# A change to a kernel

A Trainium2 kernel in raw Bass. Each change is traced through the code before it is run; then its result is given, and at the end why.

## The inputs

From the reference program:

~~~python
D_MODEL = 1024
BATCH = 1
SEQ = 512
DEPTH = 1
DEC_BATCH = 8
DEC_SEQ = 1
PAST_LEN = 1024
PAGE_SIZE = 128
POOL_WIDTH = 256
POOL_WINDOWS = (2, 4, 8, 16)
POOL_GROUPS = len(POOL_WINDOWS)
POOL_GROUP_DIM = POOL_WIDTH // POOL_GROUPS
POOL_BUF = max(POOL_WINDOWS) - 1
ATTN_HEADS = 6
HEAD_DIM = 64
ATTN_WIDTH = ATTN_HEADS * HEAD_DIM
DILATED = ((128, 1), (512, 4), (2048, 16))
ATTN_REACH = max(w for w, _ in DILATED)
ATTN_BLOCK = 128
CONV_WIDTH = D_MODEL - POOL_WIDTH - ATTN_WIDTH
CONV_KERNEL = 31
CONV_BUF = CONV_KERNEL - 1
MIX_WIDTH = POOL_WIDTH + ATTN_WIDTH + CONV_WIDTH
IN_PROJ_WIDTH = POOL_WIDTH + 3 * ATTN_WIDTH + 2 * CONV_WIDTH
N_EXPERTS = 32
TOP_K = 4
D_EXPERT = D_MODEL
SWIGLU_ALPHA = 1.702
SWIGLU_LIMIT = 7.0
MOE_BLOCK = 128
DEEPNORM_ALPHA = (2 * DEPTH) ** 0.25
DEEPNORM_BETA = (8 * DEPTH) ** -0.25
LN_EPS = 1e-5
kernel_name = "hymba_pool_dilated_conformer_moe_step"
~~~

The reference program's inputs, by name, type and shape:

~~~text
x_prompt: float32 [1, 512, 1024]
x_sample: float32 [8, 1, 1024]
state_pool: float32 [1, 8, 15, 256]
state_conv: float32 [1, 8, 30, 384]
cache_attn_k: float32 [1, 8, 1024, 6, 64]
cache_attn_v: float32 [1, 8, 1024, 6, 64]
w_in: float32 [1, 1024, 2176]
pool_w: float32 [1, 4, 64, 64]
pool_scale: float32 [1, 256]
conv_w: float32 [1, 31, 384]
conv_b: float32 [1, 384]
conv_ln_g: float32 [1, 384]
conv_ln_b: float32 [1, 384]
w_o: float32 [1, 1024, 1024]
ln1_g: float32 [1, 1024]
ln1_b: float32 [1, 1024]
router_w: float32 [1, 1024, 32]
router_b: float32 [1, 32]
expert_w_in: float32 [1, 32, 1024, 2048]
expert_b_in: float32 [1, 32, 2048]
expert_w_out: float32 [1, 32, 1024, 1024]
expert_b_out: float32 [1, 32, 1024]
ln2_g: float32 [1, 1024]
ln2_b: float32 [1, 1024]
~~~

## The kernel

This version passes the check below. Parts that the changes do not touch are left out, as marked.

~~~python
import math
from contextlib import ExitStack
import numpy as np
import concourse.bass as bass
from concourse import mybir
F32 = mybir.dt.float32
BF16 = mybir.dt.bfloat16
F16 = mybir.dt.float16
I32 = mybir.dt.int32
U32 = mybir.dt.uint32
ALU = mybir.AluOpType
ACT = mybir.ActivationFunctionType
AX = mybir.AxisListType
P = 128
D = 1024
KT = D // P
SEQ = 512
NS = 8
R = SEQ + NS
HALF = R // 2
NT = SEQ // P
POOLW, ATTW, CONVW = 256, 384, 384
# ... lines 23 to 30 left out
NE, TOPK = 32, 4
FF = 1024
FT = FF // P
ALPHA_N = 2.0 ** 0.25
EPS = 1e-5
SW_ALPHA, SW_LIMIT = 1.702, 7.0
MASKED = -1e30
FEW = P // 2
GS = 32
NQ = 4
QC = D // NQ
JG = 5
JR = JG * GS
MAXR = -(-R // GS)
# ... lines 45 to 53 stand in the diff
def _columns(widths):
    at, out = 0, {}
    for name, w in widths:
        out[name] = (at, at + w)
        at += w
    return out, at
CONST, NCONST = _columns([
    ("ident", P), ("tri", P), ("ones", P), ("mean", P), ("invw", 2), ("cnt", 2 * PBUF), ("wmask", 2 * PBUF),
    ("spread", NH * NS), ("headof", NH), ("sbias", 2 * P + 1), ("gather", NS),
    ("diag", NH * NS), ("quarter", 1), ("part", NT + 1), ("tile0", NT + 1), ("exp", NE),
    ("over", MAXN), ("job", 1), ("step", MAXR - 1), ("id32", GS), ("tie", NE), ("tie1", 1), ("place", NE)])
# ... lines 65 to 76 left out
def constants():
# ... lines 78 to 84 left out
    put("tri", (p[:, None] < p[None, :]))
# ... lines 86 to 97 left out
    put("gather", b[:, None] == np.arange(NS))
    hb = np.arange(NH * NS)
    put("diag", (h[:, None] == hb // NS) & (b[:, None] == hb % NS))
    put("quarter", p[:, None] // GS)
    put("part", np.tile(NQ * p[:, None], (1, NT + 1)))
    put("tile0", np.tile(NQ * P * np.arange(NT + 1), (P, 1)))
    put("exp", np.tile(np.arange(NE), (P, 1)))
    put("over", np.tile(JR * np.arange(MAXN), (P, 1)))
    put("job", p[:, None])
    put("step", np.tile(GS * np.arange(1, MAXR), (P, 1)))
# ... lines 108 to 111 left out
    put("id32", (p[:, None] % GS == np.arange(GS)) & (p[:, None] < 3 * NE))
    return c
def empty_lists():
    return np.tile(np.array([NQ * PAD0, 0.0], np.float32), (GS, NE * MAXQ, 1))
# ... lines 116 to 125 left out
class Chain:
    def __init__(self, eng, sem, base=0):
        self.eng, self.sem, self.base, self.n = eng, sem, base, 0
    def mark(self, ins):
        self.n += 1
        ins.then_inc(self.sem, 1)
        return self.n
    def wait(self, n=None):
        self.eng.wait_ge(self.sem, self.base + (self.n if n is None else n))
    def do(self, ins):
        self.mark(ins)
        self.wait()
def layer(nc, xT, x_prompt, x_sample, pool_prefix, conv_prefix, state_pool, state_conv, cache_k, cache_v,
# ... lines 139 to 141 left out
    x1_dram = nc.dram_tensor("x1_rows", [R, D], F32).ap()
    acc_dram = nc.dram_tensor("acc_rows", [R, D], F32).ap()
    lists_dram = nc.dram_tensor("list_rows", [GS, NE * MAXQ, 2], F32).ap()
    with ExitStack() as outer:
        def keep(name, shape, dt=F32):
            return outer.enter_context(nc.sbuf_tensor(name, shape, dt))
        def sem(name):
            return outer.enter_context(nc.semaphore(name))
        ring = keep("ring", [P, UNITS, 2048])
# ... lines 151 to 157 stand in the diff
            return cst[0:rows, lo:hi]
        unit_in = [sem(f"unit_in{u}") for u in range(UNITS)]
        lists_in = sem("lists_in")
        def load_unit(eng, e, j):
            src = e_in[bass.ds(e, 1), j] if j < KT else e_out[bass.ds(e, 1), j - KT]
            eng.dma_start(ring[:, j], src.rearrange("o p n -> p (o n)")).then_inc(unit_in[j], 16)
        first_block(nc, locals())
        moe_block(nc, locals())
def first_block(nc, o):
    xT, x_prompt, x_sample, w_in, w_o, cache_k, cache_v, state_pool, state_conv = (
        o[k] for k in "xT x_prompt x_sample w_in w_o cache_k cache_v state_pool state_conv".split())
    ring, lists, lists_in, jobs, count, brow, C, load_unit = (
        o[k] for k in "ring lists lists_in jobs count brow C load_unit".split())
    x1_dram, acc_dram, lists_dram = o["x1_dram"], o["acc_dram"], o["lists_dram"]
    flat = ring[:, :, :].rearrange("p c n -> p (c n)")
    win = flat[:, 0:KT * PROJ]
    ATTN_IN = POOLW + 3 * ATTW
    wtile = win.rearrange("p (t k n) -> p t k n", k=KT, n=P)
    def tiles_of(lo, hi):
        first = (lo - ATTN_IN) // P if lo >= ATTN_IN else (2 * CONVW + lo) // P
        return slice(first, first + (hi - lo) // P)
# ... lines 179 to 183 left out
    assert pt0 <= KT * 2 * CONVW
    pt = flat[:, pt0:pt0 + 2 * NT * SEQ].rearrange("p (u j q) -> p u j q", u=2, j=NT)
    wo0 = pt0 + 2 * NT * SEQ
    wo = flat[:, wo0:wo0 + KT * D].rearrange("p (k n) -> p k n", k=KT)
    kc0 = 6 * 4096 - NS * 2 * ATTW
    assert wo0 + KT * D <= kc0 and KT * PROJ <= kc0
    kc = flat[:, kc0:].rearrange("p (b t f) -> p b t f", b=NS, t=2)
    vc = kc
    with ExitStack() as ctx:
        def sb(name, shape, dt=F32):
            return ctx.enter_context(nc.sbuf_tensor(name, shape, dt))
        def bsem(name):
            return ctx.enter_context(nc.semaphore(name))
        xt = sb("xt", [P, KT, R])
        late = xt[:, :, :].rearrange("p k r -> p (k r)")
        l1g, l1b = late[:, 0:D], late[:, D:2 * D]
        x1t = late[:, 2 * D:4 * D].rearrange("p (u k r) -> p u k r", u=2, k=KT)
        mix = sb("mix", [P, KT, R])
# ... lines 202 to 213 left out
        x1 = conv[:, 0:2 * D].rearrange("p (u n) -> p u n", u=2)
        bout = conv[0:NE, 2 * D:3 * D]
        accs = [conv[:, 3 * D:4 * D], qT[:, :, :].rearrange("p i r -> p (i r)")[:, 0:D]]
        xtok = sb("xtok", [P, 2, D])
        ktok = xtok[:, 0, 0:2 * ATTW].rearrange("p (u f) -> p u f", u=2)
        ksam, qsam = xtok[0:NS, 1, 0:ATTW], xtok[0:NS, 1, ATTW:2 * ATTW]
        chan = sb("chan_sb", [P, NCHAN])
        pw = sb("pw", [P, 2, P])
        ppre = sb("ppre", [P, 2, NS, PBUF])
        cpre = sb("cpre", [P, 3, NS, CBUF])
        rw = sb("rw", [P, KT, NE])
        rb = sb("rb", [1, NE])
        st = sb("st", [NS + CBUF, POOLW + CONVW])
        ssc = up[:, 1, 2 * P:2 * P + 2 * NH * NS].rearrange("p (t c) -> p t c", t=2)
# ... lines 228 to 234 stand in the diff
        beats = late[0:NE, 2 * D + 28 * NE:2 * D + 29 * NE]
        own = late[0:NE, 2 * D + 29 * NE:2 * D + 29 * NE + 4]
        jw = late[0:1, 2 * D + 30 * NE:2 * D + 30 * NE + NWORD]
        btok = xtok[:, :, :].rearrange("p u n -> p (u n)")
        col48 = sb("col48", [NH * NS, 8])
        ps48 = sb("ps48", [P, 2, NH * NS])
        dg48 = sb("dg48", [NH * NS, NH * NS])
        dnew = sb("dnew", [NS, NH, NS])
        sn = sb("sn", [NS, NH])
# ... lines 244 to 263 left out
        spots = sb("spots", [P, NT + 1, TOPK], I32)
# ... lines 265 to 273 left out
        bT = [ctx.enter_context(nc.psum_tensor(f"bT{i}", [P, 512], F32)) for i in range(2)]
# ... lines 275 to 322 left out
        g_ready = bsem("gates_ready")
# ... lines 324 to 335 left out
        fields_ready = bsem("fields_ready")
        fields_turned = bsem("fields_turned")
        dve = bsem("dve_chain")
# ... lines 339 to 352 left out
        def _(sp):
# ... lines 354 to 407 left out
            sp.dma_start(bout, o["e_bout"][0]).then_inc(ld["bout"], 16)
            stepped(sp, "pv2")
            sp.wait_ge(exp_done, nsteps)
            sp.wait_ge(normed, nsteps)
            for j in range(4):
                load_unit(sp, 0, j)
            stepped(sp, f"wo{NT}")
            for j in range(4, UNITS):
                load_unit(sp, 0, j)
# ... lines 417 to 424 stand in the diff
            nc.gpsimd.memset(u[:, :, 0:CBUF], 0.0).then_inc(zeroed, 1)
            nc.gpsimd.memset(up[:, :, 0:PBUF], 0.0).then_inc(zeroed, 1)
            nc.gpsimd.memset(memb[:, :, :], 0.0).then_inc(zeroed, 1)
            nc.gpsimd.memset(gates[:, :, :], 0.0).then_inc(zeroed, 1)
            nc.gpsimd.memset(chosen4[:, :, :], 0.0).then_inc(zeroed, 1)
            for part in range(3):
                gp.dma_start(btok[part * NE:(part + 1) * NE], o["e_brow"]).then_inc(ld["brow"], 16)
            gp.wait_ge(zeroed, 5)
            sp_ch = Chain(gp, split)
            sp_ch.do(nc.gpsimd.memset(brow[:, :, :, :], 0.0))
            gp.wait_ge(ld["brow"], 48)
            by_quarter = lambda lo, hi: btok[lo:hi].rearrange("p (a c n) -> p c a n", a=2, c=NQ)
            def keep_high(lo, hi):
                for c in range(NQ):
                    sp_ch.mark(nc.gpsimd.tensor_copy(brow[lo:hi, c], by_quarter(lo, hi)[:, c]))
                sp_ch.wait()
            def take_off(lo, hi):
                for c in range(NQ):
# ... lines 443 to 451 left out
            gp.sem_inc(brow_ready, 1)
            def load_rows(i):
                src = x_prompt[0, i * P:(i + 1) * P] if i < NT else x_sample[:, 0]
                gp.dma_start(xtok[0:rows(i), i % 2], src).then_inc(ld[f"xr{i % 2}"], 16)
            def list_rows(i):
                gp.wait_ge(placed_in_lists, i + 1)
                if i == 0:
                    gp.wait_ge(copied, 48)
                for k in range(TOPK):
                    nc.gpsimd.indirect_dma_start(
                        out=lists_dram.rearrange("s q c -> (s q) c"),
                        out_offset=bass.IndirectOffsetOnAxis(ap=spots[0:rows(i), i, k:k + 1], axis=0),
                        in_=pairs[0:rows(i), i, k], in_offset=None,
                        bounds_check=GS * NE * MAXQ - 1, oob_is_err=False).then_inc(listed, 16)
            for n in range(nsteps):
                gp.wait_ge(s_recip, n + 1)
                w = (n % NT + 1) * P
                if n == NS + 2:
                    gp.wait_ge(k_stored[0], 48)
                    gp.wait_ge(k_stored[1], 32)
                    gp.wait_ge(sn_done, 1)
# ... lines 473 to 476 left out
            gp.wait_ge(conv_out, 1)
            gp.wait_ge(ld["l1"], 32)
            for i in range(NT):
                m = rows(i)
                gp.wait_ge(x_scaled, i + 1)
# ... lines 482 to 489 left out
        def _(a):
# ... lines 491 to 494 left out
            a.dma_start(lists_dram, o["lists0"]).then_inc(copied, 16)
# ... lines 496 to 502 left out
            def evac(name, dst, src, scale=1.0, func=ACT.Copy):
# ... lines 504 to 516 left out
            nc.scalar.activation(st[0:PBUF + NS, 0:POOLW], bank("states")[0:PBUF + NS, 0, 0:POOLW], ACT.Copy
# ... lines 518 to 540 left out
            for n in range(nsteps + 4):
# ... lines 542 to 553 left out
                if n >= 4:
# ... lines 555 to 562 left out
                    nc.scalar.activation(pt[:, h % 2, 0:i + 1, i * P:(i + 1) * P],
                                         bT[m % 2][:, 0:(i + 1) * P].rearrange("p (j q) -> p j q", q=P),
                                         ACT.Copy).then_inc(pt_done, 1)
# ... lines 566 to 571 left out
            nc.scalar.activation(ps48[:, :, :], bank("probs")[:, 0, 0:2 * NH * NS].rearrange("p (t c) -> p t c", t=2),
                                 ACT.Copy).then_inc(act, 1)
# ... lines 574 to 583 left out
            def gates_turned(i):
                a.wait_ge(gT_done, i + 1)
                nc.scalar.activation(gT[:, 0:rows(i)], bS[1][0:NE, 0:rows(i)], ACT.Copy).then_inc(gT_ready, 1)
            for i in range(NT + 1):
# ... lines 588 to 590 left out
                for q in range(2):
                    a.wait_ge(x1T_done, 2 * i + q + 1)
                    nc.scalar.activation(x1t[:, i % 2, 4 * q:4 * q + 4, 0:m],
                                         bT[q][:, 0:4 * m].rearrange("p (k r) -> p k r", k=4), ACT.Copy
                                         ).then_inc(x1T_ready, 1)
                if i == 2:
                    a.wait_ge(sy_done, 3)
                    sy = bS[1][:, SY0:SY0 + 3 * 2 * NS].rearrange("p (g b j) -> p g b j", g=3, j=2)
                    nc.scalar.activation(mix[0:HD, 2:5, SEQ:R], sy[0:HD, :, :, 0], ACT.Copy).then_inc(act, 1)
                    nc.scalar.activation(mix[HD:P, 2:5, SEQ:R], sy[HD:P, :, :, 1], ACT.Copy).then_inc(sy_read, 1)
# ... lines 601 to 617 left out
        def _(pe):
# ... lines 619 to 622 left out
            def project(name, lo, waits):
# ... lines 624 to 626 left out
                for h in range(2):
                    if name == "gate0":
                        pe.wait_ge(ld["xt2" if h else "xt"], 16)
                    for k in range(KT):
                        mm = nc.tensor.matmul(b[:, h, 0:HALF], wtile[:, tiles_of(lo, lo + P).start, k],
                                              xt[:, k, h * HALF:(h + 1) * HALF], start=k == 0, stop=k == KT - 1)
# ... lines 633 to 681 left out
            def project_v(i):
                b = begin(f"v{i}")
                for k in range(KT):
                    mm = nc.tensor.matmul(b[0:rows(i), 0, 0:ATTW], xt[:, k, i * P:i * P + rows(i)],
                                          wtile[:, tiles_of(POOLW + 2 * ATTW, POOLW + 3 * ATTW), k],
                                          start=k == 0, stop=k == KT - 1)
# ... lines 688 to 693 left out
            def spread_query(s):
                b = begin(f"qb{s}")
                nc.tensor.matmul(b[:, 0, 0:ATTW], C("ident", NS)[:, s:s + 1].broadcast_to([NS, P]), qsam, start=True, stop=True
# ... lines 697 to 712 left out
            def sample_probs():
# ... lines 714 to 718 left out
                nc.tensor.matmul(b[0:NS, 1, 0:NH * NS], C("gather", NH * NS), dg48[:, :], start=True, stop=True
# ... lines 720 to 743 left out
            def turn(n):
# ... lines 745 to 748 left out
                for j in range(i + 1):
                    mm = nc.tensor.transpose(bT[n % 2][:, j * P:(j + 1) * P], pr[:, n % 3, j * P:(j + 1) * P],
# ... lines 751 to 772 left out
            def out_proj(i):
                b = begin(f"wo{i}")
                if i < NT:
                    for h in range(2):
                        for k in range(KT):
                            mm = nc.tensor.matmul(b[:, h], mix[:, k, i * P:(i + 1) * P],
                                                  wo[:, k, h * 512:(h + 1) * 512], start=k == 0, stop=k == KT - 1)
                else:
                    for k in range(KT):
                        for h in range(2):
                            mm = nc.tensor.matmul(b[h * FEW:h * FEW + NS, h], mix[:, k, SEQ:R],
                                                  wo[:, k, h * 512:(h + 1) * 512], start=k == 0, stop=k == KT - 1)
                mm.then_inc(pe_step, 1)
            def router(i):
                m = rows(i)
                pe.wait_ge(x1_ready, i + 1)
                for q in range(2):
                    if i >= 1:
                        pe.wait_ge(x1T_ready, 2 * i - 1 + q)
                    for k in range(4):
                        mm = nc.tensor.transpose(bT[q][:, k * m:(k + 1) * m], x1[0:m, i % 2, (4 * q + k) * P:(4 * q + k + 1) * P],
# ... lines 794 to 801 left out
                for k in range(KT):
                    if k % 4 == 0:
                        pe.wait_ge(x1T_ready, 2 * i + k // 4 + 1)
                    mm = nc.tensor.matmul(bS[0][0:m, 0:NE], x1t[:, i % 2, k, 0:m], rw[:, k], start=False,
                                          stop=k == KT - 1)
# ... lines 807 to 815 left out
            def expert_bias(i):
                m = rows(i)
                pe.wait_ge(g_ready, i + 1)
# ... lines 819 to 850 left out
                mm = nc.tensor.matmul(bS[0][0:NE, (NT + 3) * NE:(NT + 3) * NE + 1], memb[0:rows(j), j],
                                      trib[0:rows(j), 1, 0:1], start=j == 0, stop=j == NT)
            mm.then_inc(counted, 1)
            pe.wait_ge(placed_ready, 1)
            nc.tensor.matmul(bS[0][:, (NT + 4) * NE:(NT + 6) * NE], C("ones", NE),
                             placed.rearrange("p k e -> p (k e)"), start=True, stop=True).then_inc(ordered, 1)
            for i in (NT - 1, NT):
                expert_bias(i)
            pe.wait_ge(fields_ready, 1)
# ... lines 860 to 865 stand in the diff
            V = nc.vector
            ch = Chain(d, dve)
            d.wait_ge(zeroed, 5)
            def glu(i):
                stepped(d, f"a{i}")
                emptied(d, f"gate{i}")
                V.tensor_tensor(halves(u[:, i, CBUF:]), bank(f"a{i}")[:, :, 0:HALF], halves(sig[:, i]), ALU.mult
                                ).then_inc(freed(f"a{i}"), 1)
            def conv_taps(i, lo, hi):
# ... lines 875 to 898 left out
            for i in range(3):
                ch.mark(V.tensor_tensor(pre[:, i], cpre[:, i], taps[:, i, 0:CBUF].unsqueeze(1).broadcast_to([P, NS, CBUF]),
# ... lines 901 to 907 left out
            for i in range(3):
                ins = V.tensor_scalar(cy[:, i, SEQ:R], conv8[:, i], chn("cb")[:, i:i + 1], None, ALU.add)
                (ch.mark(ins) if i < 2 else ins.then_inc(conv_done, 1))
            emptied(d, "pool1")
            ch.do(V.tensor_tensor(scr[:, :, 0:SEQ], up[:, :, PBUF:PBUF + SEQ], up[:, :, PBUF - 1:PBUF - 1 + SEQ], ALU.add))
            def double(lo, i, src, dst, w):
                p = slice(lo, P)
# ... lines 915 to 931 left out
            for i in range(2):
                ch.mark(V.tensor_tensor(pre[:, i], ppre[:, i], wm[:, i].unsqueeze(1).broadcast_to([P, NS, PBUF]), ALU.mult))
# ... lines 934 to 936 left out
            for i in range(2):
                ins = V.scalar_tensor_tensor(scr2[:, i, SEQ:R], pool8[:, i], C("invw")[:, i:i + 1],
                                             up[:, i, PBUF + SEQ:], ALU.mult, ALU.subtract)
                (ch.mark(ins) if i == 0 else ins.then_inc(pool_d, 1))
            stepped(d, "mean")
            d.wait_ge(conv_done, 1)
            for i in range(3):
                ins = V.tensor_tensor(halves(cy[:, i]), halves(cy[:, i]), bank("mean")[:, :, 0:HALF], ALU.subtract)
                (ch.mark(ins) if i < 2 else ins.then_inc(freed("mean"), 1))
# ... lines 946 to 948 left out
            def sample_scores(s):
# ... lines 950 to 952 left out
                ins = V.tensor_tensor(prod, kc[:, s], bank(f"qb{s}")[:, 0, 0:ATTW].unsqueeze(1).broadcast_to([P, 2, ATTW]),
                                      ALU.mult)
                ins.then_inc(freed(f"qb{s}"), 1)
# ... lines 956 to 970 left out
            for i in range(3):
                ins = V.tensor_tensor(mix[:, 5 + i], cy[:, i], sig[:, i], ALU.mult)
                (ch.mark(ins) if i < 2 else ins.then_inc(conv_out, 1))
# ... lines 974 to 1000 left out
            for n in range(nsteps + 1):
                if n < NS:
                    ins = sample_scores(n)
                    ins.then_inc(scored, 1) if n == NS - 1 else ch.mark(ins)
# ... lines 1005 to 1060 left out
            def route(i):
# ... lines 1062 to 1069 left out
                ch.do(V.tensor_tensor(oh4[0:m], C("exp", m).unsqueeze(1).broadcast_to([m, TOPK, NE]),
                                      chosen4[0:m, i].unsqueeze(2).broadcast_to([m, TOPK, NE]), ALU.is_equal))
# ... lines 1072 to 1077 left out
                ch.do(V.tensor_tensor(og4[0:m], oh4[0:m], pairs[0:m, i, :, 1].unsqueeze(2).broadcast_to([m, TOPK, NE]),
                                      ALU.mult))
                V.tensor_reduce(gates[0:m, i], og4[0:m].rearrange("p k e -> p e k"), AX.X, ALU.add
                                ).then_inc(g_ready, 1)
            def place_in_lists(lo, hi):
                n, first = hi - lo, (lo + 1) % 2
                two = slice(first, first + n)
# ... lines 1085 to 1088 left out
                for i in range(lo, hi):
                    V.tensor_tensor(ranked[:, i - lo], oh2[:, first + i - lo],
                                    ranks[:, i - lo].unsqueeze(1).broadcast_to([P, TOPK, NE]), ALU.mult
# ... lines 1092 to 1095 left out
                ch.do(V.tensor_tensor(past[:, 0:n * TOPK],
                                      C("step").unsqueeze(1).broadcast_to([P, n * TOPK, MAXR - 1]),
                                      flat4(rank4[:, 0:n]).unsqueeze(2).broadcast_to([P, n * TOPK, MAXR - 1]), ALU.is_le))
                ch.mark(V.scalar_tensor_tensor(flat4(spot[:, 0:n]), flat4(rank4[:, 0:n]), float(GS),
                                               flat4(chosen4[:, lo:hi]), ALU.mult, ALU.add))
                ch.do(V.tensor_reduce(flat4(wraps[:, 0:n]), past[:, 0:n * TOPK], AX.X, ALU.add))
                ch.do(V.tensor_scalar(flat4(wraps[:, 0:n]), flat4(wraps[:, 0:n]), 1.0 - GS * NE * MAXQ, None, ALU.mult))
                V.scalar_tensor_tensor(flat4(spots[:, lo:hi]), flat4(spot[:, 0:n]), float(MAXQ), flat4(wraps[:, 0:n]),
# ... lines 1104 to 1115 left out
            ch.mark(V.tensor_tensor(pairs[:, :, :, 0], C("part").unsqueeze(2).broadcast_to([P, NT + 1, TOPK]),
                                    C("tile0").unsqueeze(2).broadcast_to([P, NT + 1, TOPK]), ALU.add))
            V.tensor_copy(trib[:, 0], C("tri")).then_inc(bf_ready, 1)
            V.tensor_copy(trib[:, 1], C("ones")).then_inc(bf_ready, 1)
            def job_table():
# ... lines 1121 to 1124 left out
                ch.mark(V.scalar_tensor_tensor(key, bS[0][0:NE, (NT + 2) * NE:(NT + 3) * NE], float(NE), C("tie", NE),
                                               ALU.mult, ALU.add))
                ch.mark(V.tensor_copy(own[:, 2:3], column))
                ch.do(V.scalar_tensor_tensor(mine, column, float(NE), C("tie1", NE), ALU.mult, ALU.add))
# ... lines 1129 to 1136 left out
                ch.do(V.tensor_tensor(above, row(COUNT).unsqueeze(2).broadcast_to([P, NE, MAXN]),
                                      C("over").unsqueeze(1).broadcast_to([P, NE, MAXN]), ALU.is_gt))
                ch.do(V.tensor_reduce(row(SUM), above, AX.X, ALU.add))
                ch.do(V.tensor_scalar(row(SUM), row(SUM), 1.0, None, ALU.max))
                a, b, w = SUM, SUM2, 1
                while w < NE:
                    ch.mark(V.tensor_copy(tab[:, b, 0:w], tab[:, a, 0:w]))
                    ch.do(V.tensor_tensor(tab[:, b, w:], tab[:, a, w:], tab[:, a, 0:NE - w], ALU.add))
                    a, b, w = b, a, 2 * w
                ch.mark(V.tensor_copy(count[:, :], tab[0:1, a, NE - 1:NE]))
                ch.do(V.tensor_scalar(row(PASSED), row(a), C("job"), None, ALU.is_le))
# ... lines 1148 to 1153 stand in the diff
                ch.mark(V.tensor_tensor(row(EXPERT), row(HERE), row(EXPERT), ALU.mult))
                ch.mark(V.tensor_scalar(fields[:, 2:3], fields[:, 5:6], float(MAXN - 1), None, ALU.min))
                ch.do(V.tensor_tensor(row(HERE), row(HERE), row(COUNT), ALU.mult))
                ch.mark(V.tensor_reduce(fields[:, 1:2], row(EXPERT), AX.X, ALU.add))
                ch.do(V.tensor_reduce(fields[:, 6:7], row(HERE), AX.X, ALU.add))
                ch.do(V.scalar_tensor_tensor(fields[:, 5:6], fields[:, 2:3], -float(JR), fields[:, 6:7],
# ... lines 1160 to 1173 stand in the diff
                by3 = size[:, 0:3 * (NWORD + 1)].rearrange("p (w i) -> p w i", i=3)
                word = jw[:, 0:NWORD]
                ch.do(V.scalar_tensor_tensor(word, by3[:, 1:, 0], 8.0, by3[:, 0:NWORD, 2], ALU.mult, ALU.add))
# ... lines 1177 to 1183 stand in the diff
            for i in range(NT + 1):
                route(i)
                if i < NT - 1:
                    place_in_lists(i, i + 1)
                    acc_start(i)
                    ln1(i + 2)
            place_in_lists(NT - 1, NT + 1)
            d.wait_ge(counted, 1)
            job_table()
# ... lines 1193 to 1195 left out
            ch.wait()
def moe_block(nc, o):
    ring, lists, lists_in, brow, jobs, count, C, sem, load_unit, unit_in = (
        o[k] for k in "ring lists lists_in brow jobs count C sem load_unit unit_in".split())
    x1_dram, acc_dram = o["x1_dram"], o["acc_dram"]
    x1_quarters = x1_dram.rearrange("r (c n) -> (r c) n", n=QC)
    acc_quarters = acc_dram.rearrange("r (c n) -> (r c) n", n=QC)
    with ExitStack() as ctx:
        def sb(name, shape, dt=F32):
# ... lines 1205 to 1214 stand in the diff
        chosen = sb("chosen", [P, GS], BF16)
        idx4 = sb("idx4", [P, AHEAD, JG], I32)
        gate4 = sb("gate4", [P, AHEAD, JG])
        l2g = sb("l2g", [P, D])
        l2b = sb("l2b", [P, D])
        fin = sb("fin", [P, NT + 1, D])
        zeros = sb("zeros", [P, 1], BF16)
        bn2 = sb("bn2", [P, 2, 2, 6])
        mv2 = sb("mv2", [P, NT + 1, 5])
        pu = ctx.enter_context(nc.psum_tensor("pu", [P, JG, 2, QC], F32))
        rest = ctx.enter_context(nc.psum_tensor("rest", [P, 3, 512], F32))
        flat = rest[:, :, :].rearrange("p b n -> p (b n)")
        py = flat[:, 0:JG * QC].rearrange("p (j n) -> p j n", n=QC)
        up_done = bsem("up_done")
        down_done = bsem("down_done")
        pu_read = bsem("pu_read")
        g_ready = bsem("gate_in_sbuf")
        sig_done = bsem("sigmoid_done")
        h_ready = bsem("hidden_ready")
        hid_ready = bsem("hidden_turned")
        chosen_ready = bsem("chosen_ready")
        named = bsem("named")
        gathered = bsem("gathered")
        turned = bsem("rows_turned")
        y_done = bsem("y_done")
        y_free = bsem("y_free")
        scattered = bsem("scattered")
        gathers = bsem("gathers_begun")
        xq_zero = bsem("xq_zero")
# ... lines 1244 to 1258 left out
        def job_count(eng):
            return eng.value_load(count[0:1, 0:1], min_val=NE, max_val=MAXJ)
        block = ctx.enter_context(nc.Block())
        @block.sync
        def _(sp):
            def expert_of(b):
                return sp.value_load(jobs[0:1, 3, bass.ds(b, 1)], min_val=0, max_val=NE - 1)
            first = expert_of(1)
            for k in range(KT):
                sp.wait_ge(up_done, k + 1)
# ... lines 1269 to 1271 left out
            last = job_count(sp)
            with sp.Fori(1, MAXJ) as u:
                with sp.If(u + 1 < last):
                    e = expert_of(u + 1)
                    for k in range(KT):
                        sp.wait_ge(up_done, KT * u + k + 1)
                        load_unit(sp, e, k)
                with sp.Else():
                    sp.nop()
# ... lines 1281 to 1287 stand in the diff
            sp.wait_ge(sums_done, 1)
            for i in (0, 2, 4):
                load_sums(sp, i)
            for i in range(NT + 1):
                sp.wait_ge(y_ready, i + 1)
                dst = o["y_prompt"][0, i * P:(i + 1) * P] if i < NT else o["y_sample"][:, 0]
                sp.dma_start(dst, fin[0:rows(i), i]).then_inc(y_out, 16)
# ... lines 1295 to 1340 stand in the diff
                gp.wait_ge(scaled2, i + 1)
                nc.gpsimd.tensor_tensor(fin[0:m, i], fin[0:m, i], l2b[0:m], ALU.add).then_inc(y_ready, 1)
        @block.tensor
        def _(pe):
            def quarter(c):
                return slice(c * GS, (c + 1) * GS)
            def each_group(groups, f, j=0):
                if j + 1 < JG:
                    with pe.If(groups > j + 1):
                        each_group(groups, f, j + 1)
                return f(j)
            def up(groups, step):
                def bias(j):
                    for c in range(NQ):
                        nc.tensor.matmul(pu[quarter(c), j], chosen[:, :], brow[:, c],
                                         start=True, stop=False, skip_group_check=True)
                def unit(k, j):
                    w = ring[:, k].rearrange("p (a n) -> p a n", a=2)
                    for c in range(NQ):
                        mm = nc.tensor.matmul(pu[quarter(c), j], xgT[:, j, k], w[:, :, c * QC:(c + 1) * QC],
                                              start=False, stop=k == KT - 1, skip_group_check=True)
                    return mm
                each_group(groups, bias)
                for k in range(KT):
                    pe.wait_ge(unit_in[k], 16 * step)
                    each_group(groups, lambda j: unit(k, j)).then_inc(up_done, 1)
            def down(groups, step):
                def unit(q, j):
                    w = ring[:, KT + q].rearrange("p (f n) -> p f n", f=2)
                    for f in range(2):
                        for c in range(NQ):
                            mm = nc.tensor.matmul(py[quarter(c), j], hid[:, j, 2 * q + f],
                                                  w[:, f, c * QC:(c + 1) * QC],
                                                  start=False, stop=q == FT // 2 - 1 and f == 1, skip_group_check=True)
# ... lines 1375 to 1378 left out
                for q in range(FT // 2):
                    pe.wait_ge(unit_in[KT + q], 16 * step - 16)
                    each_group(groups, lambda j: unit(q, j)).then_inc(down_done, 1)
            last = job_count(pe)
            with pe.Fori(0, NWORD) as w:
                word = pe.value_load(jobs[0:1, 0, bass.ds(w, 1)], min_val=0, max_val=8 ** 4 - 1)
                with pe.Fori(0, 3) as i:
                    step = 3 * w + i + 1
                    sizes = word >> (3 * i)
                    with pe.If(step <= last):
                        pe.wait_ge(turned, step)
                        pe.wait_ge(chosen_ready, step)
                        pe.wait_ge(pu_read, step)
                        up((sizes >> 3) & 7, step)
                    with pe.Else():
                        pe.nop()
                    with pe.If(step > 1):
                        with pe.If(step <= last + 1):
                            pe.wait_ge(hid_ready, step)
                            pe.wait_ge(y_done, step)
                            down(sizes & 7, step)
                        with pe.Else():
                            pe.nop()
                    with pe.Else():
                        pe.nop()
        @block.scalar
        def _(a):
            def sigmoid(u):
                a.wait_ge(g_ready, u + 1)
# ... lines 1408 to 1417 stand in the diff
            sigmoid(0)
            last = job_count(a)
            with a.Fori(1, MAXJ) as u:
                with a.If(u < last):
                    sigmoid(u)
                    results(u - 1)
                with a.Else():
                    a.nop()
            results(last - 1)
# ... lines 1427 to 1439 left out
                                         scale=mv2[0:m, i - 1, 2:3]).then_inc(normed2, 1)
        @block.vector
        def _(d):
            V = nc.vector
            ch = Chain(d, dve)
            def choose(e):
                V.tensor_copy(chosen[:, :], C("id32")[:, bass.ds(e, 1)].broadcast_to([P, GS])).then_inc(chosen_ready, 1)
            def name_rows(at, u, block):
                at_job = bass.ds(block * JG, JG)
# ... lines 1449 to 1497 stand in the diff
                m = rows(i)
                d.wait_ge(acc_in[i], 16)
                for h in range(2):
                    fc.mark(V.bn_stats(bn2[0:m, i % 2, h], fin[0:m, i, h * 512:(h + 1) * 512]))
                fc.wait()
                fc.do(V.bn_aggr(mv2[0:m, i, 0:2], bn2[0:m, i % 2].rearrange("p h s -> p (h s)")))
                V.tensor_scalar(mv2[0:m, i, 1:2], mv2[0:m, i, 1:2], EPS, None, ALU.add).then_inc(var2, 1)
            def shift(i):
# ... lines 1506 to 1521 left out
_OUTS = [(1, SEQ, D), (NS, 1, D), (1, 1, PBUF, POOLW), (1, 1, CBUF, CONVW), (1, 1, SEQ, NH, HD), (1, 1, SEQ, NH, HD),
         (1, NS, PBUF, POOLW), (1, NS, CBUF, CONVW), (1, NS, 1, NH, HD), (1, NS, 1, NH, HD)]
def lay_out(inputs):
# ... lines 1525 to 1534 left out
    return {
        "xT": tiles(x.T, KT),
# ... lines 1537 to 1541 left out
        "w_in": tiles(g["w_in"][0], KT).reshape(P, KT, PROJ // P, P).swapaxes(1, 2), "pool_w": blocks, "chan": np.concatenate(per_channel, 1), "w_o": g["w_o"],
        "ln1_g": g["ln1_g"][0], "ln1_b": g["ln1_b"][0],
        "router_w": tiles(g["router_w"][0], KT), "router_b": g["router_b"],
        "e_in": np.ascontiguousarray(np.swapaxes(g["expert_w_in"][0].reshape(NE, NQ, KT, GS, 2 * FF), 1, 2)
                                     ).reshape(NE, KT, P, 2 * FF), "e_brow": g["expert_b_in"][0],
        "e_out": np.ascontiguousarray(np.transpose(g["expert_w_out"][0].reshape(NE, NQ, FT // 2, 2, GS, D),
                                                   (0, 2, 1, 4, 3, 5))).reshape(NE, FT // 2, P, 2 * D),
# ... lines 1549 to 1566 left out
~~~

## The check

Each version is built for the chip and then run in the instruction-level simulator with its race detector on. The run must end, and the outputs must be finite and agree with the reference within bounds. A version can fail by a data race, a semaphore race, a deadlock, NaN or inf, wrong values, a read of memory that it has not written, or a refusal by the build. The simulator fills memory that was never written with NaN and refuses most reads of bytes that still belong to an earlier tile. The race detector takes semaphore waits and drains, with what follows from them, as order. Queue order serves between TensorE's matmuls and transposes, except in the row-tile case below; on another engine it does not order a compute instruction's write after an earlier compute instruction's read, whatever the distance. It also counts as data races, when nothing orders them, two engines on one PSUM bank and 32-partition quadrant, reads included; two matmuls from different row tiles of one tiling mode into one bank and quadrant; and two Pool instructions in which different Q7 cores both read or both write the same 16 partitions, the cores being counted from each operand's start partition. A wait on an engine's compute instruction covers its earlier compute instructions. Most reads of SBUF or PSUM bytes last written under another tensor's name are refused, padding included.

## Change 1, to the kernel above

~~~diff
--- before.py
+++ after.py
@@ -45,9 +45,9 @@
 MAXN = -(-R // JR)
 MAXQ = JG * MAXN
 MAXJ = NE + (TOPK * R - NE) // JR
-NJT = MAXJ + 4
+NJT = MAXJ + 8
 NWORD = -(-(MAXJ + 1) // 3)
-AHEAD = 4
+AHEAD = 6
 UNITS = 12
 PAD0 = R + 4
 ORDER = (0, 30, 10, 9, 15, 11, 22, 1, 25, 21, 24, 7, 18, 5, 17, 14, 23, 2, 28, 19, 4, 16, 12, 26, 8, 20, 3, 27, 6, 29, 13, 31)
@@ -151,7 +151,7 @@
         cst = keep("cst", [P, NCONST])
         lists = keep("lists", [P, NE * MAXQ, 2])
         brow = keep("brow", [P, NQ, 2, QC], BF16)
-        jobs = keep("jobs", [1, 4, NJT], I32)
+        jobs = keep("jobs", [1, 6, NJT], I32)
         count = keep("job_count", [1, 1], I32)
         def C(name, rows=P):
             lo, hi = CONST[name]
@@ -228,7 +228,7 @@
         s48 = sb("s48", [NH * NS, 2 * P + 1])
         tab = late[:, 2 * D:2 * D + 12 * NE].rearrange("p (k e) -> p k e", e=NE)
         above = late[:, 3 * D:3 * D + NE * MAXN].rearrange("p (e t) -> p e t", t=MAXN)
-        fields = late[:, 2 * D + 12 * NE:2 * D + 12 * NE + 8]
+        fields = late[:, 2 * D + 12 * NE:2 * D + 12 * NE + 9]
         more = late[:, 2 * D + 13 * NE:2 * D + 13 * NE + JG - 1]
         jf = late[0:1, 2 * D + 14 * NE:2 * D + 14 * NE + 3 * P].rearrange("p (k b) -> p k b", k=3)
         placed = late[0:NE, 2 * D + 26 * NE:2 * D + 28 * NE].rearrange("p (k e) -> p k e", e=NE)
@@ -417,8 +417,7 @@
             sp.wait_ge(stored, 16 * (NT + 1 + 4))
             sp.wait_ge(copied, 48)
             sp.wait_ge(listed, 16 * TOPK * (NT + 1))
-            for c in range(NQ):
-                sp.dma_start(lists[c * GS:(c + 1) * GS], lists_dram).then_inc(lists_in, 16)
+            sp.dma_start(lists[:, :, :], lists_dram.unsqueeze(0).broadcast_to([NQ, GS, NE * MAXQ, 2])).then_inc(lists_in, 16)
         @block.gpsimd
         def _(gp):
             ch = Chain(gp, pool)
@@ -860,6 +859,7 @@
             for k in range(3):
                 mm = nc.tensor.matmul(bT[0][0:1, k * P:(k + 1) * P], fields[:, k:k + 1], C("ident"),
                                       start=True, stop=True)
+            mm = nc.tensor.matmul(bT[0][0:1, 3 * P:4 * P], fields[:, 0:1], C("tri"), start=True, stop=True)
             mm.then_inc(fields_turned, 1)
         @block.vector
         def _(d):
@@ -1148,6 +1148,7 @@
                 ch.mark(V.tensor_reduce(fields[:, 3:4], row(PASSED), AX.X, ALU.add))
                 ch.do(V.tensor_tensor(row(BASE), row(PASSED), row(a), ALU.mult))
                 ch.mark(V.tensor_reduce(fields[:, 4:5], row(BASE), AX.X, ALU.max))
+                ch.mark(V.tensor_scalar(fields[:, 8:9], fields[:, 3:4], float(NE), None, ALU.is_lt))
                 ch.do(V.tensor_scalar(fields[:, 7:8], fields[:, 3:4], float(NE - 1), None, ALU.min))
                 ch.mark(V.tensor_tensor(fields[:, 5:6], C("job"), fields[:, 4:5], ALU.subtract))
                 ch.do(V.tensor_scalar(row(HERE), C("exp"), fields[:, 7:8], None, ALU.is_equal))
@@ -1160,14 +1161,17 @@
                                              ALU.mult, ALU.add))
                 ch.do(V.tensor_scalar(more, C("step")[:, 0:JG - 1], fields[:, 5:6], None, ALU.is_lt))
                 ch.do(V.tensor_reduce(fields[:, 3:4], more, AX.X, ALU.add))
-                V.tensor_scalar(fields[:, 0:1], fields[:, 3:4], 1.0, None, ALU.add).then_inc(fields_ready, 1)
+                V.tensor_scalar(fields[:, 0:1], fields[:, 3:4], 1.0, fields[:, 8:9], ALU.add, ALU.mult
+                                ).then_inc(fields_ready, 1)
             def job_rows():
+                ch.mark(V.memset(jobs[:, :, :], 0))
                 d.wait_ge(fields_turned, 1)
+                ch.mark(V.tensor_copy(jobs[:, 4, :], bT[0][0:1, 3 * P:3 * P + NJT]))
+                ch.mark(V.tensor_copy(jobs[:, 5, :], bT[0][0:1, 0:NJT]))
                 ch.mark(V.memset(jf[:, 0, 0:1], 0.0))
                 ch.mark(V.tensor_copy(jf[:, 0, 1:P], bT[0][0:1, 0:P - 1]))
                 ch.do(V.tensor_copy(jf[:, 1:3], bT[0][0:1, P:3 * P].rearrange("p (k b) -> p k b", k=2)))
                 size, exp, nth = (jf[:, k] for k in range(3))
-                ch.mark(V.memset(jobs[:, :, :], 0))
                 ch.do(V.scalar_tensor_tensor(nth, exp, float(MAXN), nth, ALU.mult, ALU.add))
                 ch.mark(V.tensor_copy(jobs[:, 2, :], nth[:, 0:NJT]))
                 ch.mark(V.tensor_copy(jobs[:, 3, :], exp[:, 0:NJT]))
@@ -1177,7 +1181,7 @@
                 ch.do(V.scalar_tensor_tensor(word, word, 8.0, by3[:, 0:NWORD, 1], ALU.mult, ALU.add))
                 ch.mark(V.scalar_tensor_tensor(jobs[:, 0, 0:NWORD], word, 8.0, by3[:, 0:NWORD, 0],
                                                ALU.mult, ALU.add))
-                ch.mark(V.scalar_tensor_tensor(jobs[:, 1, 0:NJT], exp[:, 1:NJT + 1], float(NE * MAXN), nth[:, 2:NJT + 2],
+                ch.mark(V.scalar_tensor_tensor(jobs[:, 1, 0:NJT], exp[:, 1:NJT + 1], float(NE * MAXN), nth[:, 3:NJT + 3],
                                                ALU.mult, ALU.add))
             ln1(0)
             ln1(1)
@@ -1205,10 +1209,10 @@
             return ctx.enter_context(nc.sbuf_tensor(name, shape, dt))
         def bsem(name):
             return ctx.enter_context(nc.semaphore(name))
-        xq = sb("xq", [P, JG, QC])
+        xq = sb("xq", [P, 2, JG, QC])
         xgT = sb("xgT", [P, JG, KT, GS])
         hid = sb("hid", [P, JG, FT, GS])
-        y = sb("y", [P, JG, QC])
+        y = sb("y", [P, 2, JG, QC])
         gg = sb("gg", [P, JG, QC])
         uu = sb("uu", [P, JG, QC])
         ss = sb("ss", [P, JG, QC])
@@ -1281,7 +1285,7 @@
                 with sp.If(u < last):
                     e = expert_of(u)
                     for q in range(FT // 2):
-                        sp.wait_ge(down_done, FT // 2 * u + q + 1 - FT // 2)
+                        sp.wait_ge(down_done, FT // 2 * u + q + 1)
                         load_unit(sp, e, KT + q)
                 with sp.Else():
                     sp.nop()
@@ -1295,46 +1299,65 @@
             sp.wait_ge(y_out, 16 * (NT + 1))
         @block.gpsimd
         def _(gp):
-            nc.gpsimd.memset(xq[:, :, :], 0.0).then_inc(xq_zero, 1)
+            nc.gpsimd.memset(xq[:, :, :, :], 0.0).then_inc(xq_zero, 1)
             gp.wait_ge(xq_zero, 1)
-            def gather(c):
-                for j in range(JG):
+            def size_of(b):
+                return gp.value_load(jobs[0:1, 5, b], min_val=0, max_val=JG)
+            def before(b):
+                return gp.value_load(jobs[0:1, 4, b], min_val=1, max_val=JG * MAXJ)
+            def each_group(groups, f, j=0):
+                f(j)
+                if j + 1 < JG:
+                    with gp.If(groups > j + 1):
+                        each_group(groups, f, j + 1)
+            def gather(u, groups):
+                def rows_of(j):
                     nc.gpsimd.indirect_dma_start(
-                        out=xq[:, j], out_offset=None, in_=x1_quarters,
-                        in_offset=bass.IndirectOffsetOnAxis(ap=idx4[:, c, j:j + 1], axis=0),
+                        out=xq[:, u % 2, j], out_offset=None, in_=x1_quarters,
+                        in_offset=bass.IndirectOffsetOnAxis(ap=idx4[:, u % AHEAD, j:j + 1], axis=0),
                         bounds_check=NQ * R - 1, oob_is_err=False).then_inc(gathered, 16)
-            def scatter(c):
-                for j in range(JG):
+                each_group(groups, rows_of)
+            def scatter(u, groups):
+                def rows_of(j):
                     nc.gpsimd.indirect_dma_start(
-                        out=acc_quarters, out_offset=bass.IndirectOffsetOnAxis(ap=idx4[:, c, j:j + 1], axis=0),
-                        in_=y[:, j], in_offset=None, compute_op=ALU.add,
+                        out=acc_quarters, out_offset=bass.IndirectOffsetOnAxis(ap=idx4[:, u % AHEAD, j:j + 1], axis=0),
+                        in_=y[:, u % 2, j], in_offset=None, compute_op=ALU.add,
                         bounds_check=NQ * R - 1, oob_is_err=False).then_inc(scattered, 16)
-            gp.sem_inc(y_free, 2)
-            for u in range(3):
+                each_group(groups, rows_of)
+            gp.sem_inc(y_free, 3)
+            for u in range(4):
+                size = size_of(slice(u, u + 1))
                 gp.wait_ge(named, u + 1)
-                if u >= 1:
-                    gp.wait_ge(turned, u)
-                gather(u)
+                if u >= 2:
+                    gp.wait_ge(turned, u - 1)
+                gather(u, size)
+            size = size_of(slice(0, 1))
             gp.wait_ge(y_done, 3)
-            scatter(0)
+            scatter(0, size)
             last = job_count(gp)
-            with gp.Fori(0, MAXJ // AHEAD) as t:
+            with gp.Fori(0, -(-MAXJ // AHEAD)) as t:
                 for i in range(1, AHEAD + 1):
                     u = AHEAD * t + i
-                    with gp.If(u < last):
-                        gp.wait_ge(named, u + 3)
+                    with gp.If(u + 3 < last):
+                        size = size_of(bass.ds(u + 3, 1))
+                        gp.wait_ge(named, u + 4)
                         gp.wait_ge(turned, u + 2)
                         gp.sem_inc(gathers, 1)
-                        gather((i + 2) % AHEAD)
-                        gp.wait_ge(scattered, 16 * JG * u)
+                        gather(i + 3, size)
+                    with gp.Else():
+                        gp.nop()
+                    with gp.If(u < last):
+                        done, size = before(bass.ds(u, 1)), size_of(bass.ds(u, 1))
+                        gp.wait_ge(scattered, 16 * done)
                         gp.sem_inc(y_free, 1)
                         gp.wait_ge(y_done, u + 3)
                         gp.sem_inc(gathers, 1)
-                        scatter(i % AHEAD)
+                        scatter(i, size)
                     with gp.Else():
                         gp.nop()
-            gp.wait_ge(gathered, 16 * JG * (last + 2))
-            gp.wait_ge(scattered, 16 * JG * last)
+            done = before(bass.ds(last, 1))
+            gp.wait_ge(gathered, 16 * done)
+            gp.wait_ge(scattered, 16 * done)
             gp.sem_inc(sums_done, 1)
             for i in range(NT + 1):
                 m = rows(i)
@@ -1408,10 +1431,10 @@
                 nc.scalar.activation(ss[:, :, :], gg[:, :, :], ACT.Sigmoid, scale=SW_ALPHA).then_inc(sig_done, 1)
             def results(u):
                 a.wait_ge(y_free, u + 2)
-                a.wait_ge(down_done, FT // 2 * u + FT // 2)
+                a.wait_ge(down_done, FT // 2 * u + FT)
                 ring4 = gate4[:, :, :].rearrange("p q j -> p (q j)")
                 for j in range(JG):
-                    ins = nc.scalar.activation(y[:, j], py[:, j], ACT.Copy,
+                    ins = nc.scalar.activation(y[:, bass.ds(u % 2, 1), j].rearrange("p o n -> p (o n)"), py[:, j], ACT.Copy,
                                                scale=ring4[:, bass.ds((u % AHEAD) * JG + j, 1)])
                 ins.then_inc(y_done, 1)
             a.sem_inc(y_done, 2)
@@ -1449,49 +1472,56 @@
                 gate, idx = (t[:, bass.ds(u % AHEAD, 1)].rearrange("p o j -> p (o j)") for t in (gate4, idx4))
                 at.mark(V.tensor_copy(gate, lists[:, at_job, 1]))
                 V.tensor_scalar(idx, lists[:, at_job, 0], C("quarter"), None, ALU.add).then_inc(named, 1)
-            def turn_rows(u):
-                d.wait_ge(gathered, 16 * JG * (u + 1))
+            def through(b):
+                return d.value_load(jobs[0:1, 4, b], min_val=1, max_val=JG * MAXJ)
+            def turn_rows(half, groups):
+                d.wait_ge(gathered, 16 * groups)
                 V.transpose(xgT[:, :, :, :].rearrange("p j k s -> p (j k s)"),
-                            xq[:, :, :].rearrange("p j n -> p (j n)")).then_inc(turned, 1)
+                            xq[:, half].rearrange("p j n -> p (j n)")).then_inc(turned, 1)
             d.sem_inc(hid_ready, 1)
             d.sem_inc(pu_read, 1)
+            d.sem_inc(down_done, FT // 2)
             ch.mark(V.memset(zeros[:, :], 0.0))
             choose(0)
-            d.wait_ge(lists_in, 16 * NQ)
+            d.wait_ge(lists_in, 16)
             name_rows(ch, 0, 0)
-            second = d.value_load(jobs[0:1, 2, 1:2], min_val=0, max_val=NE * MAXN - 1)
-            name_rows(ch, 1, second)
+            for u in (1, 2):
+                name_rows(ch, u, d.value_load(jobs[0:1, 2, u:u + 1], min_val=0, max_val=NE * MAXN - 1))
             ch.mark(V.memset(pu[:, :, :, :], 0.0))
             ch.mark(V.memset(py, 0.0))
-            turn_rows(0)
+            turn_rows(0, through(slice(1, 2)))
             ch.wait()
             base, per_job = ch.n, 2
             last = job_count(d)
-            with d.Fori(0, MAXJ) as u:
-                with d.If(u < last):
-                    at = Chain(d, dve, base + per_job * u)
-                    packed = d.value_load(jobs[0:1, 1, bass.ds(u, 1)], min_val=0, max_val=NE * NE * MAXN - 1)
-                    e = (packed >> 7) & (NE - 1)
-                    d.wait_ge(y_free, u + 1)
-                    name_rows(at, u + 2, packed & (NE * MAXN - 1))
-                    d.wait_ge(up_done, KT * u + KT)
-                    V.tensor_scalar(gg[:, :, :], pu[:, :, 0], SW_LIMIT, None, ALU.min).then_inc(g_ready, 1)
-                    d.wait_ge(hid_ready, u + 1)
-                    V.tensor_scalar(uu[:, :, :], pu[:, :, 1], SW_LIMIT, -SW_LIMIT, ALU.min, ALU.max).then_inc(pu_read, 1)
-                    choose(e)
-                    turn_rows(u + 1)
-                    d.wait_ge(pu_read, u + 2)
-                    d.wait_ge(g_ready, u + 1)
-                    at.do(V.scalar_tensor_tensor(uu[:, :, :], uu[:, :, :], 1.0, gg[:, :, :], ALU.add, ALU.mult))
-                    d.wait_ge(sig_done, u + 1)
-                    V.tensor_tensor(uu[:, :, :], uu[:, :, :], ss[:, :, :], ALU.mult).then_inc(h_ready, 1)
-                    d.wait_ge(h_ready, u + 1)
-                    d.wait_ge(y_done, u + 2)
-                    V.transpose(hid[:, :, :, :].rearrange("p j f s -> p (j f s)"),
-                                uu[:, :, :].rearrange("p j n -> p (j n)")).then_inc(hid_ready, 1)
-                    assert at.n == per_job, at.n
-                with d.Else():
-                    d.nop()
+            with d.Fori(0, MAXJ // 2) as t:
+                for half in range(2):
+                    u = 2 * t + half
+                    with d.If(u < last):
+                        at = Chain(d, dve, base + per_job * u)
+                        packed = d.value_load(jobs[0:1, 1, bass.ds(u, 1)], min_val=0, max_val=NE * NE * MAXN - 1)
+                        e = (packed >> 7) & (NE - 1)
+                        groups = through(bass.ds(u + 2, 1))
+                        d.wait_ge(up_done, KT * u + KT)
+                        V.tensor_scalar(gg[:, :, :], pu[:, :, 0], SW_LIMIT, None, ALU.min).then_inc(g_ready, 1)
+                        d.wait_ge(hid_ready, u + 1)
+                        V.tensor_scalar(uu[:, :, :], pu[:, :, 1], SW_LIMIT, -SW_LIMIT, ALU.min, ALU.max
+                                        ).then_inc(pu_read, 1)
+                        choose(e)
+                        turn_rows(1 - half, groups)
+                        d.wait_ge(y_free, u + 1)
+                        name_rows(at, u + 3, packed & (NE * MAXN - 1))
+                        d.wait_ge(pu_read, u + 2)
+                        d.wait_ge(g_ready, u + 1)
+                        at.do(V.scalar_tensor_tensor(uu[:, :, :], uu[:, :, :], 1.0, gg[:, :, :], ALU.add, ALU.mult))
+                        d.wait_ge(sig_done, u + 1)
+                        V.tensor_tensor(uu[:, :, :], uu[:, :, :], ss[:, :, :], ALU.mult).then_inc(h_ready, 1)
+                        d.wait_ge(h_ready, u + 1)
+                        d.wait_ge(down_done, FT // 2 * u + FT // 2)
+                        V.transpose(hid[:, :, :, :].rearrange("p j f s -> p (j f s)"),
+                                    uu[:, :, :].rearrange("p j n -> p (j n)")).then_inc(hid_ready, 1)
+                        assert at.n == per_job, at.n
+                    with d.Else():
+                        d.nop()
             fc = Chain(d, sem("ln2_chain"))
             d.wait_ge(ln2_in, 32)
             def moments(i):
~~~

### Trace

1. The diff, hunk by hunk.
 - Constants: NJT goes from MAXJ+4 to MAXJ+8, and AHEAD from 4 to 6.
 - `jobs` grows to [1, 6, NJT], and `fields` to 9 columns.
 - `lists` is filled by one broadcast DMA, with `lists_in` counting 16.
 - PE: a fourth matmul goes into `bT[0]` columns 384 to 511.
 - `job_table`: `fields[:, 8:9]` is new and multiplies the size column.
 - `job_rows`: the `jobs` memset moves to the top, with new copies into rows 4 and 5. The packed row now looks three jobs ahead.
 - `xq` and `y` are doubled.
 - `down_done` is offset by 4 in SP, ACT and Vector.
 - Pool: gathers and scatters have runtime counts, and gathers run further ahead.
 - Vector: the loop is unrolled by two, `name_rows` runs three ahead, and a `y_done` wait becomes a `down_done` wait.

2. Numbers. R=520, JR=160, MAXN=4, MAXQ=20, and MAXJ=32+2048//160=44, so NJT=52 and NWORD=15. `nth[:, 3:NJT+3]` ends at 55 of 128. `fields` ends at 12·NE+9, below `more` at 13·NE. The highest job index read is last+1, at most 45, below 52. All fit.

3. Does the list DMA still fill `lists`? The source is [4, 32, 640, 2] with a zero step in front, and the destination is [128, 640, 2]. Element counts agree, partitions follow 32c+s as the four old DMAs did, and dim 0 of the SBUF side steps partitions. The Trainium skill's DMA page takes k from both slowest dims, giving k=4, and the full 16 still means everything landed. Whether the builder minds unequal ranks is not shown.

4. The prefix matmul: `fields[:, 0:1]` against `C("tri")`, where tri is p < column, gives the sum of sizes before each job. It runs after `fields_ready`, and columns 384 to 511 stay inside the bank. `start=True` clears bits and not data, so the first three results survive. For job >= last, PASSED counts 32, `fields[:, 8:9]` is 0 and the size is 0, so before(last+1) equals the total. Column 8 is written after the `ch.do` that covers column 3, and is read after several later `ch.do` waits. Closed.

5. `job_rows`. Printed order: `ch.mark(V.memset(jobs[:, :, :], 0))`, `d.wait_ge(fields_turned, 1)`, `ch.mark(V.tensor_copy(jobs[:, 4, :], ...))`, `ch.mark(V.tensor_copy(jobs[:, 5, :], ...))`. Does anything order the memset before the two copies, which overwrite 104 of its 312 elements? `mark` only increments `dve`; `wait` is what waits. `fields_turned` is raised by PE after `fields_ready`, which a Vector instruction before the memset raises, so that wait does not cover the memset. The next wait on the chain is the `ch.do` copying `jf[:, 1:3]`, after both copies. In the old text the memset was followed by `ch.do(... nth ...)` before any write to `jobs`, so it was covered. Rows 0 to 3 are still written after a `do`; only rows 4 and 5 are exposed. This is write after write on Vector with queue order alone. The Trainium skill's Vector page says its DRAIN is a start-to-start gap and not a data-visibility fence, and the check takes only waits and drains as order outside TensorE. The finding is an unordered pair on the same bytes of `jobs`, on every schedule.

6. `down_done`. Vector adds 4 before the transpose that raises `hid_ready` to 2, and PE waits `hid_ready` >= 2 before its first down. So the 4 always comes first. SP's 4u+q+1 and ACT's 4u+8 match the old values shifted. Vector's new wait 4u+4 means down(u-1) is finished, which is what rewriting `hid` needs. Closed.

7. `idx4` and `gate4` reuse. `name_rows(u+3)` takes slot (u+3)%6, last held by job u-3. Vector waits `y_free` >= u+1, and 3+(u-2) is reached after Pool waits for scatters 0 to u-3. Scatter u-3 waited for results(u-3), so the gate reads are covered too. `y`: results(u) waits `y_free` >= u+2, so scatter u-2 has finished. Closed.

8. Gathers, first trips. Pool issues gather(0) after `named` 1 and gather(1) after `named` 2, with no wait on `turned` for u=1 (`if u >= 2`). Vector then runs `turn_rows(0, through(slice(1, 2)))`, waiting `gathered` >= 16·size0. Can gather(1) help reach that count? Both raise `gathered`, and `named` 2 comes before the transpose, so both may be in flight. With size0=1 and size1=1, 16 can be made of increments from both. The Trainium skill's DMA page warns of exactly this: two DMAs in flight sharing one semaphore let a wait pass early, and it asks for one semaphore per in-flight slot. The transpose may then read `xq[:, 0]` while gather(0) still writes it.

9. A middle trip, u=10: Pool waits `turned` >= 12 and issues gather(13) while gather(12) may be outstanding. Vector at u=11 waits for 16·before(13), which both can feed. The same hazard recurs. Previously gather(u) waited for `turned` u, so only one job was in flight. The scatter wait 16·before(u) counts everything issued so far, so it is exact.

10. Deadlock and loop ends. Pool's gather(u+3) waits `named` u+4 and `turned` u+2, both raised in Vector's trip u, whose own waits need gather(u+1) and Pool's trip u-2. No cycle. Fori runs 8·6 trips on Pool and 22·2 on Vector, each guarded. At u=last-1, `turn_rows` waits for the total and transposes a finished half. The growth of `xq` and `y` is 10 KiB. The printed buffers (`ring` 96 KiB, `fin` 20 KiB and the rest) do not look near the limit.

11. Weighing. Two orderings are missing. The first met in time is the `jobs` memset against the copies into rows 4 and 5, certain on every schedule. The second is `gathered` shared by two jobs in flight, a semaphore race that also exposes `xq` to an unordered read. The forecast is a data race at `jobs`, with a semaphore race as the nearest alternative should the detector let writes on Vector follow in queue order.

Verdict before the run: it fails with a data race (chance of passing: 10 in 100).

### Result

The version failed with a data race.

~~~text
RaceCondition: Single-core race (core 0)
WRITE(jobs) without proper synchronization with prior op WRITE(jobs) which is DVE instruction #447, but this WRITE is only synchronized with DVE instructions through #445.
Prior Instruction I-2359 : DVE Memset out=[dt.int32@jobs_set:[[312, 1], [1, 312]]] mode=Const constant=0  update:S[dve_chain]++1
Current Instruction I-2361 : DVE TensorCopy wait:S[fields_turned]>=1 out=[dt.int32@jobs_set+208:[[312, 1], [1, 52]]] in=[dt.float32@bT0_set+384:[[512, 1], [1, 52]]]  update:S[dve_chain]++1
~~~

## Trying a fix

Step 5 found it: the 312-element memset of `jobs` is I-2359 (#447), and I-2361 rewrites row 4, element 208, while synchronized only through #445. The memset needs a wait of its own. Step 8's missing order, between gathers sharing `gathered`, is mended too.

~~~diff
--- before.py
+++ after.py
@@ -1165,5 +1165,5 @@
                                 ).then_inc(fields_ready, 1)
             def job_rows():
-                ch.mark(V.memset(jobs[:, :, :], 0))
+                ch.do(V.memset(jobs[:, :, :], 0))
                 d.wait_ge(fields_turned, 1)
                 ch.mark(V.tensor_copy(jobs[:, 4, :], bT[0][0:1, 3 * P:3 * P + NJT]))
@@ -1331,4 +1331,6 @@
                 if u >= 2:
                     gp.wait_ge(turned, u - 1)
+                if u >= 1:
+                    gp.wait_ge(gathered, 16 * before(slice(u, u + 1)))
                 gather(u, size)
             size = size_of(slice(0, 1))
@@ -1343,4 +1345,5 @@
                         gp.wait_ge(named, u + 4)
                         gp.wait_ge(turned, u + 2)
+                        gp.wait_ge(gathered, 16 * before(bass.ds(u + 3, 1)))
                         gp.sem_inc(gathers, 1)
                         gather(i + 3, size)
~~~

`ch.do` completes the memset before rows 4 and 5 are copied. Pool now issues a gather only after the counts of all earlier gathers, so its increments follow those that Vector's wait counts; both halves of `xq` still fill ahead of `turned`. The new waits need only gathers already issued, so no cycle arises. Nine more register loads on Pool and a hidden fault elsewhere in the reworked loop remain as risks; a pass is likelier than not. Chance of passing: 66 in 100.

The patched version passed the check.

The run confirms that the version with both mends passes; it was not run on a chip. The wait on the memset cures the reported race and gives up no part of the change. The `gathered` waits were not tested alone, and no run reported that fault. They give up the overlap of two jobs' gathers, while `xq` is still filled ahead of `turned`.

## Why change 1 failed

The rule, from the check, is that queue order on Vector does not order two writes to the same bytes; a wait that covers the first write, or a drain, must stand between them. Before the change, the memset ran ahead of a `ch.do`, whose wait covered it before any row was written.

Whether a chip would be harmed is open: no version here was run on one.

The trace in hindsight. Step 5 decided it: it named the pair, and saw that `fields_turned` does not cover the memset. It takes the place of the `job_rows` call from lines left out; the message confirms the order. Step 3's doubt about unequal ranks is settled for build and simulator, since the broadcast DMA stays in the patched version.

The second fault, in steps 8 and 9, was not reported by any run. For u=10, `turned` >= 12 does leave gather(12) possibly open while gather(13) starts, and a DMA's packets may be spread over engines with nothing ordering them across engines. In the patched version Pool waits for the earlier gathers' full count first, so the later increments are ordered after those that Vector's wait counts, which makes them safe.

To carry over. When a memset over a whole buffer is moved ahead of partial writes on the Vector engine, check that a wait or a drain covers its own completion before the first of them; a wait on another engine's semaphore serves only if the increments that it counts are ordered, through waits, after the memset or after a later Vector compute instruction or drain.
